# A change to a kernel

A Trainium2 kernel in Tile. Each change is traced through the code before it is run; then its result is given, and at the end why.

## The inputs

From the reference program:

~~~python
D_MODEL = 1024
BATCH = 1
SEQ = 256
DEPTH = 2
N_MIXERS = 2
HEAD_DIM = 64
N_HEADS = D_MODEL // HEAD_DIM
ATTN_WIDTH = N_HEADS * HEAD_DIM
ROPE_THETA = 10000.0
NORM_EPS = 1e-6
NSA_KV_HEADS = 2
NSA_GROUP = N_HEADS // NSA_KV_HEADS
NSA_KV_WIDTH = NSA_KV_HEADS * HEAD_DIM
NSA_BRANCHES = 3
CMP_LEN = 32
CMP_STRIDE = 16
CMP_HIDDEN = 256
SLC_LEN = 64
SLC_TOP = 16
WIN_LEN = 512
NSA_IN = ATTN_WIDTH + 6 * NSA_KV_WIDTH + ATTN_WIDTH + NSA_BRANCHES * N_HEADS
SLC_Q_BLOCK = 32
WIN_Q_BLOCK = 128
DIL_PATTERNS = ((128, 1), (512, 4), (2048, 16))
DIL_GROUP_HEADS = (N_HEADS - 2 * (N_HEADS // 3), N_HEADS // 3, N_HEADS // 3)
DIL_IN = 4 * ATTN_WIDTH
DIL_Q_BLOCK = 32
kernel_name = "hybrid_nsa_dilated_adaln_trunk"
_drawn_inputs = setup_inputs
def setup_inputs(seed: int = 0) -> dict:
    key = jax.random.key(seed)
    ks = jax.random.split(key, 16)
    n_a = len(range(0, DEPTH, N_MIXERS))
    n_b = len(range(1, DEPTH, N_MIXERS))
    D = D_MODEL
    def nrm(k, shape, s):
        return jax.random.normal(k, shape, jnp.float32) * s
    return {
        "x": nrm(ks[0], (BATCH, SEQ, D), 1.0),
        "c": nrm(ks[1], (BATCH, D), 1.0),
        "norm_g": 1.0 + nrm(ks[2], (DEPTH, D), 0.05),
        "ada_w": nrm(ks[3], (DEPTH, D, 3 * D), 0.5 * D ** -0.5),
        "ada_b": nrm(ks[4], (DEPTH, 3 * D), 0.02),
        "nsa_w_in": nrm(ks[5], (n_a, D, NSA_IN), D ** -0.5),
        "nsa_pe_k": nrm(ks[6], (n_a, CMP_LEN, HEAD_DIM), 0.1),
        "nsa_pe_v": nrm(ks[7], (n_a, CMP_LEN, HEAD_DIM), 0.1),
        "nsa_ck_w1": nrm(ks[8], (n_a, CMP_LEN * HEAD_DIM, CMP_HIDDEN), (CMP_LEN * HEAD_DIM) ** -0.5),
        "nsa_ck_w2": nrm(ks[9], (n_a, CMP_HIDDEN, HEAD_DIM), CMP_HIDDEN ** -0.5),
        "nsa_cv_w1": nrm(ks[10], (n_a, CMP_LEN * HEAD_DIM, CMP_HIDDEN), (CMP_LEN * HEAD_DIM) ** -0.5),
        "nsa_cv_w2": nrm(ks[11], (n_a, CMP_HIDDEN, HEAD_DIM), CMP_HIDDEN ** -0.5),
        "nsa_w_out": nrm(ks[12], (n_a, ATTN_WIDTH, D), ATTN_WIDTH ** -0.5),
        "dil_w_in": nrm(ks[13], (n_b, D, DIL_IN), D ** -0.5),
        "dil_w_out": nrm(ks[14], (n_b, ATTN_WIDTH, D), ATTN_WIDTH ** -0.5),
        "final_g": 1.0 + nrm(ks[15], (D,), 0.05),
    }
def setup_inputs(seed=0):
    import zlib
    import numpy as np
    out = dict(_drawn_inputs(seed))
    spreads = {}
    factors = {'norm_g': 5.12,
     'ada_b': 4.402,
     'nsa_pe_k': 8.0,
     'nsa_pe_v': 8.0,
     'nsa_ck_w1': 4.085,
     'nsa_ck_w2': 4.026}
    for name, (base, spread) in spreads.items():
        noise = np.random.default_rng([zlib.crc32(name.encode()), seed]).standard_normal(out[name].shape)
        drawn = base * np.exp(spread * noise) if base else spread * noise
        out[name] = jnp.asarray(drawn.astype(out[name].dtype))
    for name, factor in factors.items():
        out[name] = (out[name] * factor).astype(out[name].dtype)
    return out
~~~

## The kernel

This version passes the check below.

~~~python
import math
from contextlib import ExitStack
import concourse.bass as bass
import concourse.tile as tile
from concourse import mybir
from concourse._compat import with_exitstack
F32 = mybir.dt.float32
F32R = mybir.dt.float32r
AF = mybir.ActivationFunctionType
ALU = mybir.AluOpType
AX = mybir.AxisListType
T, D, NH, DH = 256, 1024, 16, 64
EPS = 1e-6
NEG = -1e30
CO = {}
_off = 0
for _n, _w in (("ident", 128), ("rope", 256), ("causal", 256), ("g0", 256), ("g1", 256), ("g2", 256),
               ("cmask", 32), ("bd", 8), ("sel", 32), ("ginv", 3), ("gsel", 512)):
    CO[_n] = (_off, _off + _w)
    _off += _w
CW = _off
GRP = (0, 6, 11, 16)
def const_table():
    import numpy as np
    t = np.zeros((128, CW), np.float32)
    def put(n, a):
        t[:, CO[n][0]:CO[n][1]] = a.reshape(128, -1)
    put("ident", np.eye(128, dtype=np.float32))
    half = DH // 2
    inv = np.float32(10000.0) ** (-np.arange(half, dtype=np.float32) / np.float32(half))
    ang = np.arange(T, dtype=np.float32)[:, None] * inv[None, :]
    co, si = np.cos(ang), np.sin(ang)
    tab = np.concatenate([co, co, -si, si], axis=1).reshape(2, 128, 128)
    put("rope", np.ascontiguousarray(tab.transpose(1, 0, 2)))
    q = np.arange(128)[:, None] + 128
    s = np.arange(256)[None, :]
    d = q - s
    neg = np.float32(NEG)
    zero = np.float32(0)
    put("causal", np.where(d >= 0, zero, neg))
    put("g0", np.where((d >= 0) & (d <= 128), zero, neg))
    put("g1", np.where((d >= 0) & (d % 4 == 0), zero, neg))
    put("g2", np.where((d >= 0) & (d % 16 == 0), zero, neg))
    tt = (np.arange(128)[:, None, None] + 128 * np.arange(2)[None, :, None])
    n = np.arange(16)[None, None, :]
    put("cmask", np.where((16 * n + 31 <= tt) & (n < 15), zero, neg))
    p = np.arange(128)[:, None]
    put("bd", (p // 16 == np.arange(8)[None, :]).astype(np.float32))
    put("sel", (p % 32 == np.arange(32)[None, :]).astype(np.float32))
    put("ginv", np.broadcast_to(np.array([1 / 6, 1 / 5, 1 / 5], np.float32), (128, 3)))
    gs = np.zeros((128, 4, 128), np.float32)
    for j, (a, b) in enumerate(((0, 0), (1, 1), (1, 2), (2, 2))):
        gs[a, j, :64] = 1
        gs[b, j, 64:] = 1
    put("gsel", gs)
    return t
@with_exitstack
def trunk_kernel(ctx: ExitStack, tc: tile.TileContext, x, c, norm_g, ada_w, ada_b, w_in, pe_k, pe_v,
                 ck1, ck2, cv1, cv2, w_out, dw_in, dw_out, final_g, consts, out):
    nc = tc.nc
    PS = bass.MemoryType.PSUM
    one = ctx.enter_context(tc.tile_pool(name="one", bufs=1))
    wk = ctx.enter_context(tc.tile_pool(name="wk", bufs=2))
    pp = ctx.enter_context(tc.tile_pool(name="pp", bufs=1, space=PS))
    ctx.enter_context(tc.manual_schedule(engines={mybir.EngineType.SP}))
    V, S, G, PE = nc.vector, nc.scalar, nc.gpsimd, nc.tensor
    uid = [0]
    BUFS = {"a4": 11, "hl4": 3, "w2": 7, "pt": 4, "raw": 5, "wh": 4, "wl": 4, "w1": 4, "sm": 8}
    def sb(shape, tag, dt=F32):
        uid[0] += 1
        return wk.tile(shape, dt, name=f"{tag}_{uid[0]}", tag=tag, bufs=BUFS[tag])
    def cst(shape, name, dt=F32):
        return one.tile(shape, dt, name=name)
    PB = {"lin": 3, "s": 2, "t": 2, "o": 1}
    def ps(tag, shape=(128, 512), dt=F32):
        uid[0] += 1
        return pp.tile(list(shape), dt, name=f"ps{tag}_{uid[0]}", tag=tag, bufs=PB[tag])
    def f32(ap):
        return ap.bitcast(F32)
    def split(raw, dve_share=0.25):
        h, l = sb(list(raw.shape), "wh", F32R), sb(list(raw.shape), "wl", F32R)
        S.activation(h, raw, AF.Copy)
        n = raw.shape[-1]
        a = int(round(n * dve_share / 16)) * 16
        if a:
            V.tensor_tensor(l[..., :a], raw[..., :a], f32(h[..., :a]), op=ALU.subtract)
        if a < n:
            G.tensor_tensor(l[..., a:], raw[..., a:], f32(h[..., a:]), op=ALU.subtract)
        return h, l
    vec = cst([72, 128], "vec")
    nc.sync.dma_start(vec[0:8, :], c.rearrange("o (k p) -> (o k) p", p=128))
    ct = cst([128, CW], "ct")
    nc.sync.dma_start(ct[:, 0:128], consts[:, 0:128])
    ident = ct[:, 0:128]
    nc.scalar.dma_start(vec[8:24, :], norm_g.rearrange("l (k p) -> (l k) p", p=128))
    nc.scalar.dma_start(vec[24:72, :], ada_b.rearrange("l (k p) -> (l k) p", p=128))
    xs = [cst([128, D], f"x{i}") for i in range(2)]
    for i in range(2):
        nc.sync.dma_start(xs[i], x[128 * i:128 * (i + 1), :])
    def cc(n, a=0, b=None):
        lo, hi = CO[n]
        return ct[:, lo + a:(hi if b is None else lo + b)]
    ones = cst([128, 128], "ones")
    V.memset(ones, 1.0)
    mhalf = cst([128, 1], "mhalf")
    V.memset(mhalf, -0.5)
    identr = cst([128, 128], "identr", F32R)
    V.tensor_copy(identr, ident)
    adav = ada_w.rearrange("l (k p) (s n) -> l p k s n", p=128, s=3)
    front = {}
    def load_front(k):
        rows = slice(128 * k, 128 * (k + 1))
        a = []
        for b in range(2):
            t_ = sb([128, 4, 2, 128], "a4")
            for s in range(2):
                nc.sync.dma_start(t_[:, :, s, :], adav[0, :, 4 * b:4 * b + 4, s, 128 * k:128 * (k + 1)])
            a.append(t_)
        r1 = sb([128, 944], "raw")
        nc.sync.dma_start(r1[:, 0:640], w_in[rows, 0:640])
        nc.sync.dma_start(r1[:, 640:688], w_in[rows, 2816:2864])
        nc.sync.dma_start(r1[:, 688:944], w_in[rows, 1024:1280])
        r2 = sb([128, 512], "raw")
        nc.sync.dma_start(r2, w_in[rows, 1280:1792])
        front[k] = a, r1, r2
    pv = ps("t")
    PE.transpose(pv[:, 0:72], vec, ident[0:72, 0:72])
    vT = cst([128, 72], "vT")
    V.tensor_copy(vT, pv[:, 0:72])
    cs = cst([128, 8], "cs")
    ce = cst([128, 8], "ce")
    S.activation(ce, vT[:, 0:8], AF.Exp, scale=-1.0)
    V.tensor_scalar(ce, ce, 1.0, None, op0=ALU.add)
    V.reciprocal(ce, ce)
    V.tensor_tensor(cs, ce, vT[:, 0:8], op=ALU.mult)
    b1 = cst([128, 2, 8], "b1")
    for l in range(2):
        V.tensor_scalar(b1[:, l, :], vT[:, 24 + 24 * l + 8:24 + 24 * l + 16], 1.0, None, op0=ALU.add)
    def bshift(l, k):
        return vT[:, 24 + 24 * l + k:24 + 24 * l + k + 1]
    def gcol(l, k):
        return vT[:, 8 + 8 * l + k:8 + 8 * l + k + 1]
    Acol = cst([128, 2, 8], "Acol")
    Bcol = cst([128, 2, 8], "Bcol")
    def normed(xt):
        t_ = sb([128, D], "a4")
        ss = sb([128, 4], "sm")
        S.activation(t_, xt, AF.Square, accum_out=ss[:, 0:1])
        G.tensor_scalar(ss[:, 1:2], ss[:, 0:1], 1.0 / D, EPS, op0=ALU.mult, op1=ALU.add)
        G.tensor_tensor(ss[:, 2:3], ss[:, 1:2], mhalf, op=ALU.pow)
        return t_, ss[:, 2:3]
    hHt = cst([128, 8, T], "hH", F32R)
    hLt = cst([128, 8, T], "hL", F32R)
    xnT = [sb([128, 4, T], "a4") for _ in range(2)]
    xn = []
    for i in range(2):
        t_, r = normed(xs[i])
        V.tensor_scalar(t_, xs[i], r, None, op0=ALU.mult)
        xn.append(t_)
    for kk in range(4):
        p = ps("t")
        for j in range(2):
            for i in range(2):
                PE.transpose(p[:, j * 256 + i * 128:j * 256 + (i + 1) * 128],
                             xn[i][:, (2 * kk + j) * 128:(2 * kk + j + 1) * 128], ident)
        S.activation(xnT[kk // 2][:, 2 * (kk % 2):2 * (kk % 2) + 2, :], p.rearrange("p (a b) -> p a b", a=2), AF.Copy)
    acc = {}
    for i in range(2):
        acc["A", i] = ps("lin")
    acc["B", 0] = ps("lin")
    acc["B", 1] = ps("o")
    for i in range(2):
        acc["C", i] = ps("s")
    for k in range(8):
        load_front(k)
    for k in range(8):
        a, r1, r2 = front[k]
        g = sb([128, 2, 128], "w1")
        V.tensor_scalar(g, a[0][:, 0], cs[:, 0:1], None, op0=ALU.mult)
        for r in range(1, 8):
            V.scalar_tensor_tensor(g, a[r // 4][:, r % 4], cs[:, r:r + 1], g, op0=ALU.mult, op1=ALU.add)
        pc = ps("t")
        for s in range(2):
            PE.matmul(pc[:, s:s + 1], g[:, s, :], ones[:, 0:1], start=True, stop=True)
        V.tensor_scalar(Bcol[:, 0, k:k + 1], pc[:, 0:1], bshift(0, k), None, op0=ALU.add)
        V.tensor_scalar(Acol[:, 0, k:k + 1], pc[:, 1:2], b1[:, 0, k:k + 1], gcol(0, k), op0=ALU.add, op1=ALU.mult)
        hf = sb([128, T], "w1")
        V.tensor_scalar(hf, xnT[k // 4][:, k % 4, :], Acol[:, 0, k:k + 1], Bcol[:, 0, k:k + 1],
                        op0=ALU.mult, op1=ALU.add)
        S.activation(hHt[:, k, :], hf, AF.Copy)
        V.tensor_tensor(hLt[:, k, :], hf, f32(hHt[:, k, :]), op=ALU.subtract)
        w1h, w1l = split(r1, 0.0)
        w2h, w2l = split(r2, 0.0)
        for n, wh, wl, lo, hi in (("A", w1h, w1l, 0, 512), ("B", w1h, w1l, 512, 944), ("C", w2h, w2l, 0, 512)):
            for i in range(2):
                tk = slice(128 * i, 128 * (i + 1))
                o = acc[n, i][:, 0:hi - lo]
                PE.matmul(o, hHt[:, k, tk], wh[:, lo:hi], start=(k == 0), stop=False)
                PE.matmul(o, hLt[:, k, tk], wh[:, lo:hi], start=False, stop=False)
                PE.matmul(o, hHt[:, k, tk], wl[:, lo:hi], start=False, stop=(k == 7))
    nc.sync.dma_start(ct[:, 128:CW], consts[:, 128:CW])
    def load_chunk(w, lo, hi):
        ts = []
        for b in range(4):
            r = sb([128, 2, hi - lo], "raw")
            nc.sync.dma_start(r, w[256 * b:256 * (b + 1), lo:hi].rearrange("(k p) n -> p k n", p=128))
            ts.append(r)
        return ts
    def lin_tok(ts, n, share=0.25):
        hs = [split(r, share) for r in ts]
        for i in range(2):
            o = ps("lin")[:, 0:n]
            tk = slice(128 * i, 128 * (i + 1))
            for k in range(8):
                h, l = hs[k // 2]
                kk = k % 2
                PE.matmul(o, hHt[:, k, tk], h[:, kk, :], start=(k == 0), stop=False)
                PE.matmul(o, hLt[:, k, tk], h[:, kk, :], start=False, stop=False)
                PE.matmul(o, hHt[:, k, tk], l[:, kk, :], start=False, stop=(k == 7))
            yield o
    def split_chunk(ts, share=0.25):
        return [split(r, share) for r in ts]
    def lin_feat(hs, b):
        o = ps("lin")[:, 0:T]
        cb = slice(128 * b, 128 * (b + 1))
        for k in range(8):
            h, l = hs[k // 2]
            kk = k % 2
            PE.matmul(o, h[:, kk, cb], hHt[:, k, :], start=(k == 0), stop=False)
            PE.matmul(o, h[:, kk, cb], hLt[:, k, :], start=False, stop=False)
            PE.matmul(o, l[:, kk, cb], hHt[:, k, :], start=False, stop=(k == 7))
        return o
    def rope(src, i, n):
        lo = CO["rope"][0] + 128 * i
        cosb = ct[:, lo:lo + 64][:, None, :].to_broadcast([128, n, 64])
        s0 = ct[:, lo + 64:lo + 96][:, None, :].to_broadcast([128, n, 32])
        s1 = ct[:, lo + 96:lo + 128][:, None, :].to_broadcast([128, n, 32])
        t1 = sb([128, n, 64], "w2")
        t2 = sb([128, n, 64], "w2")
        V.tensor_tensor(t1, src, cosb, op=ALU.mult)
        V.tensor_tensor(t2[:, :, 0:32], src[:, :, 32:64], s0, op=ALU.mult)
        V.tensor_tensor(t2[:, :, 32:64], src[:, :, 0:32], s1, op=ALU.mult)
        G.tensor_tensor(t1, t1, t2, op=ALU.add)
        return t1
    def q_stack(src, i, n, dst):
        qf = rope(src, i, n)
        hl = sb([128, n, 128], "hl4", F32R)
        S.activation(hl[:, :, 0:64], qf, AF.Copy)
        G.tensor_tensor(hl[:, :, 64:128], qf, f32(hl[:, :, 0:64]), op=ALU.subtract)
        for a, m, d in dst:
            p = ps("t", dt=F32R).rearrange("p (a b) -> p a b", a=4)
            for j in range(m):
                PE.transpose(p[:, j, :], hl[:, a + j, :], identr)
            V.tensor_copy(d[:, :, 128 * i:128 * (i + 1)], f32(p[:, 0:m, :]))
    def k_stack(src, i, n, dst):
        kf = rope(src, i, n)
        kb = kf[:, :, None, :].to_broadcast([128, n, 2, 64])
        kh = sb([128, n, 2, 64], "hl4", F32R)
        kl = sb([128, n, 2, 64], "hl4", F32R)
        S.activation(kh, kb, AF.Copy)
        G.tensor_tensor(kl, kb, f32(kh), op=ALU.subtract)
        for a, dH, dL in dst:
            for srct, d, eng in ((kh, dH, 0), (kl, dL, 1)):
                p = ps("t", dt=F32R).rearrange("p (a b) -> p a b", a=4)
                for j in range(4):
                    PE.transpose(p[:, j, :], srct[:, a + j].rearrange("p a b -> p (a b)"), identr)
                d = d[:, :, 128 * i:128 * (i + 1)]
                if eng:
                    S.activation(d, f32(p), AF.Copy)
                else:
                    V.tensor_copy(d, f32(p))
    gHt = cst([128, 8, T], "gH", F32R)
    gLt = cst([128, 8, T], "gL", F32R)
    qst = [sb([128, 4, T], "a4", F32R) for _ in range(4)]
    kHH = sb([128, 2, 2, T], "a4", F32R)
    kLL = sb([128, 2, 2, T], "a4", F32R)
    qpT = [sb([128, 4, T], "a4") for _ in range(2)]
    v0 = cst([128, 2, 2, 2, 64], "v0")
    ge = cst([128, 2, NH, 3], "ge")
    AK = [cst([128, 2, 288], f"ak{j}") for j in range(2)]
    for j in range(2):
        G.memset(AK[j][:, :, 255:288], 0.0)
    cd = [sb([128, 4, 2, 64], "w2") for i in range(2)]
    def q_plain(src, i, n, pr):
        qp = sb([128, n, 64], "w2")
        S.activation(qp, src, AF.Copy)
        a = 0
        while a < n // 2:
            pa = pr + a
            m = min(n // 2 - a, 4 - pa % 4)
            p = ps("t").rearrange("p (a b) -> p a b", a=4)
            for j in range(m):
                PE.transpose(p[:, j, :], qp[:, 2 * (a + j):2 * (a + j) + 2, :].rearrange("p a b -> p (a b)"), ident)
            S.activation(qpT[pa // 4][:, pa % 4:pa % 4 + m, 128 * i:128 * (i + 1)], p[:, 0:m, :], AF.Copy)
            a += m
    for i in range(2):
        B = acc["B", i]
        q2 = B[:, 0:128].rearrange("p (h d) -> p h d", d=64)
        S.activation(ge[:, i].rearrange("p a b -> p (a b)"), B[:, 128:176], AF.Exp, scale=-1.0)
        V.tensor_scalar(ge[:, i], ge[:, i], 1.0, None, op0=ALU.add)
        S.activation(cd[i], B[:, 176:432].rearrange("p (a d) -> p a d", d=64)[:, :, None, :].to_broadcast([128, 4, 2, 64]),
                     AF.Copy)
        q_plain(q2, i, 2, 4)
        q_stack(q2, i, 2, [(0, 2, qst[2][:, 0:2, :])])
    for i in range(2):
        C = acc["C", i].rearrange("p (s kv g d) -> p s kv g d", s=2, kv=2, g=2)
        S.activation(v0[:, i], C[:, :, 1], AF.Copy)
        kt = sb([128, 4, 64], "w2")
        S.activation(kt.rearrange("p (s g) d -> p s g d", s=2), C[:, :, 0], AF.Copy)
        k_stack(kt, i, 4, [(0, kHH.rearrange("p s g t -> p (s g) t"), kLL.rearrange("p s g t -> p (s g) t"))])
    for i in range(2):
        A = acc["A", i].rearrange("p (h d) -> p h d", d=64)
        q_plain(A, i, 8, 0)
        q_stack(A, i, 8, [(0, 4, qst[0]), (4, 4, qst[1])])
    for i, o in enumerate(lin_tok(load_chunk(w_in, 640, 1024), 384)):
        q6 = o.rearrange("p (h d) -> p h d", d=64)
        q_plain(q6, i, 6, 5)
        q_stack(q6, i, 6, [(0, 2, qst[2][:, 2:4, :]), (2, 4, qst[3])])
    def load_w1(w):
        ts = []
        for b in range(4):
            r = sb([128, 4, 256], "raw")
            nc.sync.dma_start(r, w[512 * b:512 * (b + 1), :].rearrange("(k p) n -> p k n", p=128))
            ts.append(r)
        return ts
    pe2 = cst([32, 128], "pe2")
    nc.scalar.dma_start(pe2[0:16, :], pe_k.rearrange("(j r) d -> j (r d)", r=2))
    nc.scalar.dma_start(pe2[16:32, :], pe_v.rearrange("(j r) d -> j (r d)", r=2))
    w2d = cst([128, 2, 2, 64], "w2d")
    w2v = cst([128, 2, 64], "w2v")
    ck2v = ck2.rearrange("(b p) d -> p b d", p=128)
    for j in range(2):
        nc.scalar.dma_start(w2d[:, :, j, :], ck2v)
    nc.scalar.dma_start(w2v, cv2.rearrange("(b p) d -> p b d", p=128))
    w1 = [load_w1(ck1), load_w1(cv1)]
    pt = ps("t")
    PE.transpose(pt[:, 0:32], pe2, ident[0:32, 0:32])
    peT = cst([128, 2, 16], "peT")
    V.tensor_copy(peT, pt[:, 0:32].rearrange("p (a b) -> p a b", a=2))
    h1T = ps("o").rearrange("p (kv b m) -> p kv b m", kv=2, b=8)
    for kv in range(2):
        p = ps("t").rearrange("p (g t) -> p g t", g=2)
        for g in range(2):
            for i in range(2):
                PE.transpose(p[:, g, 128 * i:128 * (i + 1)], cd[i][:, 2 * kv + g].rearrange("p a b -> p (a b)"), ident)
        S.activation(AK[kv][0:64, :, 0:256], p[0:64], AF.Copy)
        S.activation(AK[kv][64:128, :, 0:255], p[64:128, :, 1:256], AF.Copy)
        blk = sb([128, 16, 2, 16], "w2")
        av = AK[kv].rearrange("p g (n s r) -> p g n s r", s=8, r=2)
        for b in range(2):
            src = av[:, :, b:16 + b, :, 0].rearrange("p g n s -> p s g n")
            for g in range(2):
                V.tensor_tensor(blk[:, 8 * b:8 * b + 8, g], src[:, :, g],
                                peT[:, kv, 8 * b:8 * b + 8][:, :, None].to_broadcast([128, 8, 16]), op=ALU.add)
        ph = ps("s")
        for j in range(16):
            q = j % 4
            PE.matmul(ph[32 * q:32 * q + 32, 0:256], blk[:, j].rearrange("p a b -> p (a b)"),
                      w1[kv][j // 4][:, j % 4, :], start=(j < 4), stop=(j >= 12), skip_group_check=True)
        h1 = sb([128, 256], "w1")
        S.activation(h1, ph[:, 0:256], AF.Copy)
        for b in range(2):
            PE.matmul(h1T[:, kv, b, 0:32], h1[:, 128 * b:128 * (b + 1)], cc("sel"), start=True, stop=True)
    hv = h1T[:, :, 0:2, :]
    e1 = cst([128, 2, 2, 32], "e1")
    sl = cst([128, 2, 2, 32], "sl")
    S.activation(e1, hv, AF.Exp, scale=-1.0)
    V.tensor_scalar(e1, e1, 1.0, None, op0=ALU.add)
    V.reciprocal(e1, e1)
    V.tensor_tensor(sl, hv, e1, op=ALU.mult)
    svd = sb([128, 4, 8, 16], "w2")
    G.tensor_copy(svd, sl[:, 1].rearrange("p b (g n) -> p (b g) n", g=2)[:, :, None, :].to_broadcast([128, 4, 8, 16]))
    pk = ps("t")
    for b in range(2):
        PE.matmul(pk[:, 0:32], w2d[:, b].rearrange("p a d -> p (a d)"), sl[:, 0, b, :], start=(b == 0), stop=(b == 1))
    kbd = cst([128, 2, 32], "kbd")
    G.memset(kbd, 0.0)
    for j in range(2):
        V.tensor_copy(kbd[64 * j:64 * j + 64, :, 16 * j:16 * j + 16],
                      pk[64 * j:64 * j + 64, 0:32].rearrange("p (g n) -> p g n", g=2))
    vbd = sb([128, 2, 8, 64], "a4")
    for g in range(2):
        pvv = ps("o")
        for b in range(2):
            PE.matmul(pvv[:, 0:64], svd[:, 2 * b + g].rearrange("p a b -> p (a b)"), w2v[:, b, :],
                      start=(b == 0), stop=(b == 1))
        V.tensor_tensor(vbd[:, g], pvv[:, 0:64][:, None, :].to_broadcast([128, 8, 64]),
                        cc("bd")[:, :, None].to_broadcast([128, 8, 64]), op=ALU.mult)
    pcT = cst([128, 2, T], "pcT")
    for i in range(2):
        tk = slice(128 * i, 128 * (i + 1))
        p = ps("s")
        for a in range(8):
            PE.matmul(p[:, 32 * a:32 * a + 32], qpT[a // 4][:, a % 4, tk], kbd[:, a // 4, :], start=True, stop=True)
        sc = sb([128, 16, 16], "w1")
        pvw = p[:, 0:256].rearrange("p (h n) -> p h n", h=16)
        V.scalar_tensor_tensor(sc, pvw, 0.125, cc("cmask", 16 * i, 16 * i + 16)[:, None, :].to_broadcast([128, 16, 16]),
                               op0=ALU.mult, op1=ALU.add)
        mx = sb([128, 4, 16], "sm")
        V.tensor_reduce(mx[:, 0], sc, axis=AX.X, op=ALU.max)
        V.tensor_scalar(mx[:, 0], mx[:, 0], -1e29, None, op0=ALU.max)
        V.tensor_tensor(sc, sc, mx[:, 0][:, :, None].to_broadcast([128, 16, 16]), op=ALU.subtract)
        S.activation(sc, sc, AF.Exp)
        V.tensor_reduce(mx[:, 1], sc, axis=AX.X, op=ALU.add)
        V.tensor_scalar(mx[:, 1], mx[:, 1], 0.5, None, op0=ALU.max)
        V.tensor_tensor(mx[:, 2], mx[:, 1], ge[:, i, :, 0], op=ALU.mult)
        V.reciprocal(mx[:, 3], mx[:, 2])
        V.tensor_tensor(sc, sc, mx[:, 3][:, :, None].to_broadcast([128, 16, 16]), op=ALU.mult)
        p = ps("t")
        for g in range(2):
            PE.transpose(p[:, 128 * g:128 * g + 128], sc[:, 8 * g:8 * g + 8, :].rearrange("p a b -> p (a b)"), ident)
        S.activation(pcT[:, :, tk], p[:, 0:256].rearrange("p (g t) -> p g t", g=2), AF.Copy)
    causal = cc("causal")
    zr = [sb([128, 4, T], "a4") for _ in range(2)]
    def z0_block(hs, p):
        o = lin_feat(hs, p % 4)
        th = sb([128, T], "w1")
        S.activation(th, o, AF.Tanh, scale=0.5)
        V.scalar_tensor_tensor(zr[p // 4][:, p % 4, :], th, 1.0, o, op0=ALU.add, op1=ALU.mult)
    def pair0(pr):
        g = pr // 4
        for i in range(2):
            W = 128 * (i + 1)
            tk = slice(128 * i, 128 * (i + 1))
            nb = i + 1
            am = sb([128, 2, 2], "sm")
            den = sb([128, 2, 2], "sm")
            pts = []
            for hh in range(2):
                h = 2 * pr + hh
                sp = ps("s")[:, 0:2 * W].rearrange("p (s w) -> p s w", s=2)
                q_ = qst[h // 4][:, h % 4, tk]
                PE.matmul(sp, q_, kHH[:, :, g, 0:W], start=True, stop=False)
                PE.matmul(sp, q_, kLL[:, :, g, 0:W], start=False, stop=True)
                pt = sb([128, 2, 256], "pt")
                for s in range(2):
                    V.tensor_tensor_reduce(pt[:, s, 0:W], sp[:, s], causal[:, 256 - W:256], -0.125, 3e38,
                                           op0=ALU.add, op1=ALU.min, accum_out=am[:, hh, s:s + 1])
                    S.activation(pt[:, s, 0:W], pt[:, s, 0:W], AF.Exp, scale=-1.0, bias=am[:, hh, s:s + 1],
                                 accum_out=den[:, hh, s:s + 1])
                pts.append(pt)
            rr = sb([128, 2, 2], "sm")
            V.tensor_tensor(rr, den, ge[:, i, 2 * pr:2 * pr + 2, 1:3], op=ALU.mult)
            V.reciprocal(rr, rr)
            o = ps("o")
            for hh in range(2):
                pt = pts[hh]
                for s in range(2):
                    G.tensor_scalar(pt[:, s, 0:W], pt[:, s, 0:W], rr[:, hh, s:s + 1], 0.0, op0=ALU.mult, op1=ALU.add)
                p = ps("t").rearrange("p (a b) -> p a b", a=4)
                for s in range(2):
                    for b in range(nb):
                        PE.transpose(p[:, nb * s + b, :], pt[:, s, 128 * b:128 * (b + 1)], ident)
                pT = sb([128, 4, 128], "w2")
                if hh:
                    S.activation(pT[:, 0:2 * nb], p[:, 0:2 * nb], AF.Copy)
                else:
                    V.tensor_copy(pT[:, 0:2 * nb], p[:, 0:2 * nb])
                for s in range(2):
                    for b in range(nb):
                        PE.matmul(o[64 * hh:64 * hh + 64, 0:128], v0[:, b, s, g, :], pT[:, nb * s + b, :],
                                  start=(s == 0 and b == 0), stop=False, skip_group_check=True)
            PE.matmul(o[:, 0:128], vbd[:, g, 2 * (pr % 4):2 * (pr % 4) + 2, :].rearrange("p a d -> p (a d)"),
                      pcT[:, g, tk], start=False, stop=True, skip_group_check=True)
            gf = sb([128, 128], "w1")
            V.scalar_tensor_tensor(gf, o[:, 0:128], 0.5, zr[pr // 4][:, pr % 4, tk], op0=ALU.mult, op1=ALU.mult)
            S.activation(gHt[:, pr, tk], gf, AF.Copy)
            V.tensor_tensor(gLt[:, pr, tk], gf, f32(gHt[:, pr, tk]), op=ALU.subtract)
    def gemv(l, lo):
        g = sb([128, 512], "w2")
        for b in range(4):
            r = sb([128, 2, 512], "raw")
            nc.sync.dma_start(r, ada_w[l, 256 * b:256 * (b + 1), lo:lo + 512].rearrange("(k p) n -> p k n", p=128))
            for kk in range(2):
                k = 2 * b + kk
                if k == 0:
                    V.tensor_scalar(g, r[:, kk], cs[:, 0:1], None, op0=ALU.mult)
                else:
                    V.scalar_tensor_tensor(g, r[:, kk], cs[:, k:k + 1], g, op0=ALU.mult, op1=ALU.add)
        return g
    def bcast_row(dst, row):
        nc.sync.dma_start(dst, bass.AP(tensor=row.tensor, offset=row.offset, ap=[[0, 128], [1, D]]))
    gate = cst([128, D], "gate")
    def make_gate(l, n):
        if n == 0:
            bcast_row(gate, ada_b[l, 2 * D:3 * D])
        g = gemv(l, 2048 + 512 * n)
        p = ps("lin")
        PE.matmul(p, ones, g, start=True, stop=True)
        cols = slice(512 * n, 512 * (n + 1))
        V.tensor_tensor(gate[:, cols], p, gate[:, cols], op=ALU.add)
    def make_AB(l, q):
        g = gemv(l, 512 * q)
        p = ps("lin")
        for j in range(4):
            PE.matmul(p[:, j:j + 1], g[:, 128 * j:128 * (j + 1)], ones[:, 0:1], start=True, stop=True)
        kk = slice(4 * (q % 2), 4 * (q % 2) + 4)
        lo = 24 + 24 * l + 4 * q
        if q < 2:
            V.tensor_tensor(Bcol[:, l, kk], p[:, 0:4], vT[:, lo:lo + 4], op=ALU.add)
        else:
            V.tensor_tensor(Acol[:, l, kk], p[:, 0:4], b1[:, l, kk], op=ALU.add)
            V.tensor_tensor(Acol[:, l, kk], Acol[:, l, kk], vT[:, 8 * l + 4 * q:8 * l + 4 * q + 4], op=ALU.mult)
    for pr in range(8):
        if pr % 4 == 0:
            zh = split_chunk(load_chunk(w_in, 1792 + 128 * pr, 1792 + 128 * pr + 512))
        z0_block(zh, pr)
        pair0(pr)
        if pr < 2:
            make_gate(0, pr)
        elif pr < 6:
            make_AB(1, pr - 2)
    def out_proj(w, after):
        oacc = {(n, i): ps("s" if (n, i) == (1, 1) else "lin") for i in range(2) for n in range(2)}
        def step(k, i):
            h, lo = hs[k]
            tk = slice(128 * i, 128 * (i + 1))
            for n in range(2):
                cols = slice(512 * n, 512 * (n + 1))
                o = oacc[n, i]
                PE.matmul(o, gHt[:, k, tk], h[:, cols], start=(k == 0), stop=False)
                PE.matmul(o, gLt[:, k, tk], h[:, cols], start=False, stop=False)
                PE.matmul(o, gHt[:, k, tk], lo[:, cols], start=False, stop=(k == 7))
        hs = {}
        for k in range(8):
            r = sb([128, D], "raw")
            nc.sync.dma_start(r, w[128 * k:128 * (k + 1), :])
            hs[k] = split(r, 0.5)
            step(k, 0)
            if k < 4:
                step(k, 1)
        for i in range(2):
            if i:
                for k in range(4, 8):
                    step(k, 1)
            for n in range(2):
                cols = slice(512 * n, 512 * (n + 1))
                t_ = sb([128, 512], "w2")
                V.tensor_tensor(t_, oacc[n, i], gate[:, cols], op=ALU.mult)
                V.tensor_tensor(xs[i][:, cols], xs[i][:, cols], t_, op=ALU.add)
            after(i)
    def norm1(i):
        t_, r = normed(xs[i])
        V.tensor_scalar(t_, xs[i], r, None, op0=ALU.mult)
        tk = slice(128 * i, 128 * (i + 1))
        for kk in range(2):
            p = ps("t").rearrange("p (a b) -> p a b", a=4)
            for j in range(4):
                k = 4 * kk + j
                PE.transpose(p[:, j, :], t_[:, 128 * k:128 * (k + 1)], ident)
            for j in range(4):
                k = 4 * kk + j
                hf = sb([128, 128], "w1")
                V.tensor_scalar(hf, p[:, j, :], Acol[:, 1, k:k + 1], Bcol[:, 1, k:k + 1], op0=ALU.mult, op1=ALU.add)
                S.activation(hHt[:, k, tk], hf, AF.Copy)
                V.tensor_tensor(hLt[:, k, tk], hf, f32(hHt[:, k, tk]), op=ALU.subtract)
    out_proj(w_out, norm1)
    o32 = [sb([128, 4, T], "a4") for _ in range(2)]
    am1 = cst([128, 2, NH], "am1")
    den1 = cst([128, 2, NH], "den1")
    def proj1(lo):
        for o in lin_tok(load_chunk(dw_in, lo, lo + 512), 512):
            yield o.rearrange("p (h d) -> p h d", d=64)
    def heads1(cq):
        kh = [sb([128, 4, T], "a4", F32R) for _ in range(2)]
        kl = [sb([128, 4, T], "a4", F32R) for _ in range(2)]
        for i, o in enumerate(proj1(1024 + 512 * cq)):
            k_stack(o, i, 8, [(0, kh[0], kl[0]), (4, kh[1], kl[1])])
        qq = [sb([128, 4, T], "a4", F32R) for _ in range(2)]
        for i, o in enumerate(proj1(512 * cq)):
            q_stack(o, i, 8, [(0, 4, qq[0]), (4, 4, qq[1])])
        v1 = sb([128, 2, 8, 64], "a4")
        for i, o in enumerate(proj1(2048 + 512 * cq)):
            S.activation(v1[:, i], o, AF.Copy)
        for ph in range(4):
            pr = 4 * cq + ph
            for i in range(2):
                W = 128 * (i + 1)
                nb = i + 1
                tk = slice(128 * i, 128 * (i + 1))
                pt = sb([128, 2, 256], "pt")
                rr = sb([128, 2], "sm")
                for hh in range(2):
                    hl = 2 * ph + hh
                    h = 2 * pr + hh
                    gi = 0 if h < GRP[1] else (1 if h < GRP[2] else 2)
                    mk = cc(f"g{gi}")
                    sp = ps("s")[:, 0:W]
                    PE.matmul(sp, qq[hl // 4][:, hl % 4, tk], kh[hl // 4][:, hl % 4, 0:W], start=True, stop=False)
                    PE.matmul(sp, qq[hl // 4][:, hl % 4, tk], kl[hl // 4][:, hl % 4, 0:W], start=False, stop=True)
                    V.tensor_tensor_reduce(pt[:, hh, 0:W], sp, mk[:, 256 - W:256], -0.125, 3e38, op0=ALU.add,
                                           op1=ALU.min, accum_out=am1[:, i, h:h + 1])
                    S.activation(pt[:, hh, 0:W], pt[:, hh, 0:W], AF.Exp, scale=-1.0, bias=am1[:, i, h:h + 1],
                                 accum_out=den1[:, i, h:h + 1])
                V.reciprocal(rr, den1[:, i, 2 * pr:2 * pr + 2])
                for hh in range(2):
                    G.tensor_scalar(pt[:, hh, 0:W], pt[:, hh, 0:W], rr[:, hh:hh + 1], 0.0, op0=ALU.mult, op1=ALU.add)
                p = ps("t").rearrange("p (a b) -> p a b", a=4)
                for hh in range(2):
                    for b in range(nb):
                        PE.transpose(p[:, nb * hh + b, :], pt[:, hh, 128 * b:128 * (b + 1)], ident)
                pT = sb([128, 4, 128], "w2")
                if i:
                    S.activation(pT[:, 0:2 * nb], p[:, 0:2 * nb], AF.Copy)
                else:
                    V.tensor_copy(pT[:, 0:2 * nb], p[:, 0:2 * nb])
                o = ps("o")
                for hh in range(2):
                    for b in range(nb):
                        PE.matmul(o[64 * hh:64 * hh + 64, 0:128], v1[:, b, 2 * ph + hh, :], pT[:, nb * hh + b, :],
                                  start=(b == 0), stop=(b == nb - 1), skip_group_check=True)
                S.activation(o32[pr // 4][:, pr % 4, tk], o[:, 0:128], AF.Copy)
    heads1(0)
    make_gate(1, 0)
    make_gate(1, 1)
    heads1(1)
    alT = cst([3, T], "alT")
    pal = ps("t")
    for i in range(2):
        a = sb([128, 2, 16], "sm")
        w_ = sb([128, 16], "sm")
        V.tensor_reduce(w_[:, 0:1], am1[:, i], axis=AX.X, op=ALU.min)
        S.activation(a[:, 0], am1[:, i], AF.Exp, scale=-1.0, bias=w_[:, 0:1])
        V.tensor_tensor(a[:, 1], a[:, 0], den1[:, i], op=ALU.mult)
        for gi in range(3):
            V.tensor_reduce(w_[:, 4 + gi:5 + gi], a[:, 1, GRP[gi]:GRP[gi + 1]], axis=AX.X, op=ALU.add)
        V.tensor_tensor(w_[:, 8:11], w_[:, 4:7], cc("ginv"), op=ALU.mult)
        V.tensor_reduce(w_[:, 1:2], w_[:, 8:11], axis=AX.X, op=ALU.add)
        V.reciprocal(w_[:, 2:3], w_[:, 1:2])
        V.tensor_scalar(w_[:, 12:15], w_[:, 8:11], w_[:, 2:3], 3.0, op0=ALU.mult, op1=ALU.mult)
        PE.transpose(pal[0:3, 128 * i:128 * (i + 1)], w_[:, 12:15], ident)
    V.tensor_copy(alT, pal[0:3, 0:T])
    aB = cst([128, 4, T], "aB")
    for half in range(2):
        p = ps("t").rearrange("p (a t) -> p a t", a=2)
        for j in range(2):
            PE.matmul(p[:, j, :], ct[0:3, CO["gsel"][0] + 128 * (2 * half + j):CO["gsel"][0] + 128 * (2 * half + j + 1)],
                      alT, start=True, stop=True)
        S.activation(aB[:, 2 * half:2 * half + 2, :], p, AF.Copy, scale=0.5)
    PG = (0, 0, 0, 1, 1, 2, 3, 3)
    for pr in range(8):
        if pr % 4 == 0:
            zh = split_chunk(load_chunk(dw_in, 3072 + 128 * pr, 3072 + 128 * pr + 512))
        o = lin_feat(zh, pr % 4)
        th = sb([128, T], "w1")
        S.activation(th, o, AF.Tanh, scale=0.5)
        V.scalar_tensor_tensor(th, th, 1.0, o, op0=ALU.add, op1=ALU.mult)
        ao = sb([128, T], "w1")
        G.tensor_tensor(ao, o32[pr // 4][:, pr % 4, :], aB[:, PG[pr], :], op=ALU.mult)
        V.tensor_tensor(th, th, ao, op=ALU.mult)
        S.activation(gHt[:, pr, :], th, AF.Copy)
        V.tensor_tensor(gLt[:, pr, :], th, f32(gHt[:, pr, :]), op=ALU.subtract)
    fg = sb([128, D], "a4")
    bcast_row(fg, final_g)
    def finish(i):
        y, r = normed(xs[i])
        V.scalar_tensor_tensor(y, xs[i], r, fg, op0=ALU.mult, op1=ALU.mult)
        nc.sync.dma_start(out[0, 128 * i:128 * (i + 1), :], y)
    out_proj(dw_out, finish)
_INS = ["x", "c", "norm_g", "ada_w", "ada_b", "nsa_w_in", "nsa_pe_k", "nsa_pe_v", "nsa_ck_w1", "nsa_ck_w2",
        "nsa_cv_w1", "nsa_cv_w2", "nsa_w_out", "dil_w_in", "dil_w_out", "final_g"]
_DROP = {"x", "nsa_w_in", "nsa_pe_k", "nsa_pe_v", "nsa_ck_w1", "nsa_ck_w2", "nsa_cv_w1", "nsa_cv_w2", "nsa_w_out",
         "dil_w_in", "dil_w_out"}
_OUTS = [((1, 256, 1024), "float32")]
def build_program(arrays_only=False, **inputs):
    import numpy as _np
    arrays = {}
    for name in _INS:
        a = _np.ascontiguousarray(inputs[name])
        if name in _DROP:
            a = a[0]
        arrays[f"in_{name}_dram"] = a
    arrays["in_consts_dram"] = const_table()
    return arrays
def kernel(**inputs):
    import numpy as _np
    import concourse.bacc as _bacc
    import concourse.tile as _tile
    from concourse import mybir as _mybir
    from concourse.bass_utils import run_bass_kernel_spmd as _run
    nc = _bacc.Bacc("TRN2", target_bir_lowering=False, num_devices=1)
    arrays = build_program(**inputs)
    args = [nc.dram_tensor(n, a.shape, _mybir.dt.from_np(a.dtype), kind="ExternalInput").ap()
            for n, a in arrays.items()]
    for i, (shape, dtype) in enumerate(_OUTS):
        args.append(nc.dram_tensor(f"out_{i}_dram", shape, _mybir.dt.from_np(_np.dtype(dtype)),
                                   kind="ExternalOutput").ap())
    with _tile.TileContext(nc) as tc:
        trunk_kernel(tc, *args)
    r = _run(nc, [arrays], core_ids=[0])
    got = tuple(r.results[0][f"out_{i}_dram"] for i in range(len(_OUTS)))
    return got[0]
~~~

## The check

Each version is built for the chip and then run in the instruction-level simulator with its race detector on. The run must end, and the outputs must be finite and agree with the reference within bounds. A version can fail by a data race, a semaphore race, a deadlock, NaN or inf, wrong values, a read of memory that it has not written, or a refusal by the build. The simulator fills memory that was never written with NaN and refuses most reads of bytes that still belong to an earlier tile. Tile gives a tile its slot at its first write; tiles of one tag take their slots in the order in which the code first writes them, while other ready work may be reordered; a deadlock over slots is found when the kernel is built.

## Change 1, to the kernel above

~~~diff
--- before.py
+++ after.py
@@ -65,7 +65,7 @@
     ctx.enter_context(tc.manual_schedule(engines={mybir.EngineType.SP}))
     V, S, G, PE = nc.vector, nc.scalar, nc.gpsimd, nc.tensor
     uid = [0]
-    BUFS = {"a4": 11, "hl4": 3, "w2": 7, "pt": 4, "raw": 5, "wh": 4, "wl": 4, "w1": 4, "sm": 8}
+    BUFS = {"a4": 11, "hl4": 3, "w2": 7, "pt": 4, "raw": 5, "wh": 4, "wl": 4, "w1": 6, "sm": 8}
     def sb(shape, tag, dt=F32):
         uid[0] += 1
         return wk.tile(shape, dt, name=f"{tag}_{uid[0]}", tag=tag, bufs=BUFS[tag])
@@ -175,13 +175,18 @@
         load_front(k)
     for k in range(8):
         a, r1, r2 = front[k]
-        g = sb([128, 2, 128], "w1")
-        V.tensor_scalar(g, a[0][:, 0], cs[:, 0:1], None, op0=ALU.mult)
-        for r in range(1, 8):
-            V.scalar_tensor_tensor(g, a[r // 4][:, r % 4], cs[:, r:r + 1], g, op0=ALU.mult, op1=ALU.add)
+        g = [sb([128, 2, 128], "w1") for _ in range(2)]
+        for r in range(4):
+            for b in range(2):
+                q = 4 * b + r
+                if r == 0:
+                    V.tensor_scalar(g[b], a[b][:, r], cs[:, q:q + 1], None, op0=ALU.mult)
+                else:
+                    V.scalar_tensor_tensor(g[b], a[b][:, r], cs[:, q:q + 1], g[b], op0=ALU.mult, op1=ALU.add)
         pc = ps("t")
         for s in range(2):
-            PE.matmul(pc[:, s:s + 1], g[:, s, :], ones[:, 0:1], start=True, stop=True)
+            for b in range(2):
+                PE.matmul(pc[:, s:s + 1], g[b][:, s, :], ones[:, 0:1], start=(b == 0), stop=(b == 1))
         V.tensor_scalar(Bcol[:, 0, k:k + 1], pc[:, 0:1], bshift(0, k), None, op0=ALU.add)
         V.tensor_scalar(Acol[:, 0, k:k + 1], pc[:, 1:2], b1[:, 0, k:k + 1], gcol(0, k), op0=ALU.add, op1=ALU.mult)
         hf = sb([128, T], "w1")
@@ -281,9 +286,7 @@
     for j in range(2):
         G.memset(AK[j][:, :, 255:288], 0.0)
     cd = [sb([128, 4, 2, 64], "w2") for i in range(2)]
-    def q_plain(src, i, n, pr):
-        qp = sb([128, n, 64], "w2")
-        S.activation(qp, src, AF.Copy)
+    def q_plain(qp, i, n, pr):
         a = 0
         while a < n // 2:
             pa = pr + a
@@ -293,29 +296,47 @@
                 PE.transpose(p[:, j, :], qp[:, 2 * (a + j):2 * (a + j) + 2, :].rearrange("p a b -> p (a b)"), ident)
             S.activation(qpT[pa // 4][:, pa % 4:pa % 4 + m, 128 * i:128 * (i + 1)], p[:, 0:m, :], AF.Copy)
             a += m
+    def q_copy(src, n):
+        qp = sb([128, n, 64], "w2")
+        S.activation(qp, src, AF.Copy)
+        return qp
+    qp0, qp8, kts = [], [], []
     for i in range(2):
         B = acc["B", i]
-        q2 = B[:, 0:128].rearrange("p (h d) -> p h d", d=64)
+        qp8.append(q_copy(B[:, 0:128].rearrange("p (h d) -> p h d", d=64), 2))
         S.activation(ge[:, i].rearrange("p a b -> p (a b)"), B[:, 128:176], AF.Exp, scale=-1.0)
         V.tensor_scalar(ge[:, i], ge[:, i], 1.0, None, op0=ALU.add)
         S.activation(cd[i], B[:, 176:432].rearrange("p (a d) -> p a d", d=64)[:, :, None, :].to_broadcast([128, 4, 2, 64]),
                      AF.Copy)
-        q_plain(q2, i, 2, 4)
-        q_stack(q2, i, 2, [(0, 2, qst[2][:, 0:2, :])])
-    for i in range(2):
+    for i in range(2):
+        qp0.append(q_copy(acc["A", i].rearrange("p (h d) -> p h d", d=64), 8))
         C = acc["C", i].rearrange("p (s kv g d) -> p s kv g d", s=2, kv=2, g=2)
-        S.activation(v0[:, i], C[:, :, 1], AF.Copy)
         kt = sb([128, 4, 64], "w2")
-        S.activation(kt.rearrange("p (s g) d -> p s g d", s=2), C[:, :, 0], AF.Copy)
-        k_stack(kt, i, 4, [(0, kHH.rearrange("p s g t -> p (s g) t"), kLL.rearrange("p s g t -> p (s g) t"))])
-    for i in range(2):
-        A = acc["A", i].rearrange("p (h d) -> p h d", d=64)
-        q_plain(A, i, 8, 0)
-        q_stack(A, i, 8, [(0, 4, qst[0]), (4, 4, qst[1])])
-    for i, o in enumerate(lin_tok(load_chunk(w_in, 640, 1024), 384)):
-        q6 = o.rearrange("p (h d) -> p h d", d=64)
+        V.tensor_copy(kt.rearrange("p (s g) d -> p s g d", s=2), C[:, :, 0])
+        kts.append(kt)
+        V.tensor_copy(v0[:, i], C[:, :, 1])
+    zh = split_chunk(load_chunk(w_in, 1792, 2304))
+    qrest = load_chunk(w_in, 640, 1024)
+    for i in range(2):
+        k_stack(kts[i], i, 4, [(0, kHH.rearrange("p s g t -> p (s g) t"), kLL.rearrange("p s g t -> p (s g) t"))])
+    for i in range(2):
+        q_stack(qp0[i], i, 8, [(0, 4, qst[0]), (4, 4, qst[1])])
+        q_plain(qp0[i], i, 8, 0)
+    zr = [sb([128, 4, T], "a4") for _ in range(2)]
+    def z0_block(hs, p):
+        o = lin_feat(hs, p % 4)
+        th = sb([128, T], "w1")
+        S.activation(th, o, AF.Tanh, scale=0.5)
+        V.scalar_tensor_tensor(zr[p // 4][:, p % 4, :], th, 1.0, o, op0=ALU.add, op1=ALU.mult)
+    for p_ in range(4):
+        z0_block(zh, p_)
+    for i in range(2):
+        q_stack(qp8[i], i, 2, [(0, 2, qst[2][:, 0:2, :])])
+        q_plain(qp8[i], i, 2, 4)
+    for i, o in enumerate(lin_tok(qrest, 384)):
+        q6 = q_copy(o.rearrange("p (h d) -> p h d", d=64), 6)
+        q_stack(q6, i, 6, [(0, 2, qst[2][:, 2:4, :]), (2, 4, qst[3])])
         q_plain(q6, i, 6, 5)
-        q_stack(q6, i, 6, [(0, 2, qst[2][:, 2:4, :]), (2, 4, qst[3])])
     def load_w1(w):
         ts = []
         for b in range(4):
@@ -411,12 +432,6 @@
             PE.transpose(p[:, 128 * g:128 * g + 128], sc[:, 8 * g:8 * g + 8, :].rearrange("p a b -> p (a b)"), ident)
         S.activation(pcT[:, :, tk], p[:, 0:256].rearrange("p (g t) -> p g t", g=2), AF.Copy)
     causal = cc("causal")
-    zr = [sb([128, 4, T], "a4") for _ in range(2)]
-    def z0_block(hs, p):
-        o = lin_feat(hs, p % 4)
-        th = sb([128, T], "w1")
-        S.activation(th, o, AF.Tanh, scale=0.5)
-        V.scalar_tensor_tensor(zr[p // 4][:, p % 4, :], th, 1.0, o, op0=ALU.add, op1=ALU.mult)
     def pair0(pr):
         g = pr // 4
         for i in range(2):
@@ -452,10 +467,7 @@
                     for b in range(nb):
                         PE.transpose(p[:, nb * s + b, :], pt[:, s, 128 * b:128 * (b + 1)], ident)
                 pT = sb([128, 4, 128], "w2")
-                if hh:
-                    S.activation(pT[:, 0:2 * nb], p[:, 0:2 * nb], AF.Copy)
-                else:
-                    V.tensor_copy(pT[:, 0:2 * nb], p[:, 0:2 * nb])
+                S.activation(pT[:, 0:2 * nb], p[:, 0:2 * nb], AF.Copy)
                 for s in range(2):
                     for b in range(nb):
                         PE.matmul(o[64 * hh:64 * hh + 64, 0:128], v0[:, b, s, g, :], pT[:, nb * s + b, :],
@@ -465,18 +477,18 @@
             gf = sb([128, 128], "w1")
             V.scalar_tensor_tensor(gf, o[:, 0:128], 0.5, zr[pr // 4][:, pr % 4, tk], op0=ALU.mult, op1=ALU.mult)
             S.activation(gHt[:, pr, tk], gf, AF.Copy)
-            V.tensor_tensor(gLt[:, pr, tk], gf, f32(gHt[:, pr, tk]), op=ALU.subtract)
+            G.tensor_tensor(gLt[:, pr, tk], gf, f32(gHt[:, pr, tk]), op=ALU.subtract)
     def gemv(l, lo):
-        g = sb([128, 512], "w2")
+        g = [sb([128, 512], "w2") for _ in range(2)]
         for b in range(4):
             r = sb([128, 2, 512], "raw")
             nc.sync.dma_start(r, ada_w[l, 256 * b:256 * (b + 1), lo:lo + 512].rearrange("(k p) n -> p k n", p=128))
             for kk in range(2):
                 k = 2 * b + kk
-                if k == 0:
-                    V.tensor_scalar(g, r[:, kk], cs[:, 0:1], None, op0=ALU.mult)
+                if b == 0:
+                    V.tensor_scalar(g[kk], r[:, kk], cs[:, k:k + 1], None, op0=ALU.mult)
                 else:
-                    V.scalar_tensor_tensor(g, r[:, kk], cs[:, k:k + 1], g, op0=ALU.mult, op1=ALU.add)
+                    V.scalar_tensor_tensor(g[kk], r[:, kk], cs[:, k:k + 1], g[kk], op0=ALU.mult, op1=ALU.add)
         return g
     def bcast_row(dst, row):
         nc.sync.dma_start(dst, bass.AP(tensor=row.tensor, offset=row.offset, ap=[[0, 128], [1, D]]))
@@ -486,14 +498,16 @@
             bcast_row(gate, ada_b[l, 2 * D:3 * D])
         g = gemv(l, 2048 + 512 * n)
         p = ps("lin")
-        PE.matmul(p, ones, g, start=True, stop=True)
+        for b in range(2):
+            PE.matmul(p, ones, g[b], start=(b == 0), stop=(b == 1))
         cols = slice(512 * n, 512 * (n + 1))
         V.tensor_tensor(gate[:, cols], p, gate[:, cols], op=ALU.add)
     def make_AB(l, q):
         g = gemv(l, 512 * q)
         p = ps("lin")
         for j in range(4):
-            PE.matmul(p[:, j:j + 1], g[:, 128 * j:128 * (j + 1)], ones[:, 0:1], start=True, stop=True)
+            for b in range(2):
+                PE.matmul(p[:, j:j + 1], g[b][:, 128 * j:128 * (j + 1)], ones[:, 0:1], start=(b == 0), stop=(b == 1))
         kk = slice(4 * (q % 2), 4 * (q % 2) + 4)
         lo = 24 + 24 * l + 4 * q
         if q < 2:
@@ -502,9 +516,10 @@
             V.tensor_tensor(Acol[:, l, kk], p[:, 0:4], b1[:, l, kk], op=ALU.add)
             V.tensor_tensor(Acol[:, l, kk], Acol[:, l, kk], vT[:, 8 * l + 4 * q:8 * l + 4 * q + 4], op=ALU.mult)
     for pr in range(8):
-        if pr % 4 == 0:
-            zh = split_chunk(load_chunk(w_in, 1792 + 128 * pr, 1792 + 128 * pr + 512))
-        z0_block(zh, pr)
+        if pr == 2:
+            zh = split_chunk(load_chunk(w_in, 2304, 2816))
+            for p_ in range(4, 8):
+                z0_block(zh, p_)
         pair0(pr)
         if pr < 2:
             make_gate(0, pr)
@@ -559,7 +574,7 @@
     am1 = cst([128, 2, NH], "am1")
     den1 = cst([128, 2, NH], "den1")
     def proj1(lo):
-        for o in lin_tok(load_chunk(dw_in, lo, lo + 512), 512):
+        for o in lin_tok(load_chunk(dw_in, lo, lo + 512), 512, 0.6):
             yield o.rearrange("p (h d) -> p h d", d=64)
     def heads1(cq):
         kh = [sb([128, 4, T], "a4", F32R) for _ in range(2)]
@@ -640,7 +655,7 @@
     PG = (0, 0, 0, 1, 1, 2, 3, 3)
     for pr in range(8):
         if pr % 4 == 0:
-            zh = split_chunk(load_chunk(dw_in, 3072 + 128 * pr, 3072 + 128 * pr + 512))
+            zh = split_chunk(load_chunk(dw_in, 3072 + 128 * pr, 3072 + 128 * pr + 512), 0.6)
         o = lin_feat(zh, pr % 4)
         th = sb([128, T], "w1")
         S.activation(th, o, AF.Tanh, scale=0.5)
~~~

### Trace

**Step 1. The diff, hunk by hunk.**
- `BUFS`: tag `w1` goes from 4 to 6 slots. `w2` stays at 7, `a4` at 11 and `raw` at 5.
- Front loop: `g` becomes two `w1` tiles, and the `pc` columns become two-matmul groups.
- `q_plain` loses its copy, and `q_copy` makes a `w2` tile.
- The B, A and C evacuations are hoisted: lists `qp8`, `qp0`, `kts` (all `w2`), with `kt` and `v0` copied on VectorE.
- The gate chunk `zh` and `qrest` are loaded early; `zr` and `z0_block` move up.
- `pair0`: the `pT` copy is always on ScalarE, and `gLt` is written on GpSimd.
- `gemv` returns two `w2` tiles; `make_gate` and `make_AB` accumulate them.
- The `pr` loop runs blocks 4 to 7 at `pr == 2`. The split share becomes 0.6 in two places.

**Step 2. Does the larger `w1` fit in SBUF?** The tags use bufs times the largest tile, in bytes per partition.
- `a4`: `[128, 4, 256]` F32 is 4096 × 11 = 45056.
- `hl4`: `[128, 8, 128]` is 4096 × 3 = 12288.
- `w2`: 512 floats, 2048 × 7 = 14336.
- `pt`: 2048 × 4 = 8192.
- `raw`: `[128, D]` is 4096 × 5 = 20480.
- `wh` and `wl`: 4096 × 4 each, 32768 together.
- `w1`: 256 floats, 1024 × 6 = 6144 (before: 4096).
- `sm`: `mx` has 64 floats, 256 × 8 = 2048.

The `wk` sum is 141312; before the change it was 139264.

**Step 3. The `one` pool.** `CW` = 128 + 256 + 256 + 768 + 32 + 8 + 32 + 3 + 512 = 1995, so `ct` takes 7980, or 8000 rounded to 32.
- `vec` 512, `ct` 8000, `x0` and `x1` 8192, `ones` 512, `identr` 512: 17728.
- `hH`, `hL`, `gH`, `gL`: 32768, running 50496.
- `v0` 2048, `ge` 384, `ak0` and `ak1` 4608: running 57536.
- `gate` 4096, `pcT` 2048, `kbd` 256, `aB` 4096, `alT` 1024, `w2d` 1024, `w2v` 512: running 70592.
- `mhalf` 32 rounded, `vT` 288, `cs` and `ce` 64, `b1`, `Acol` and `Bcol` 192, `pe2` 512, `peT` 128, `e1` and `sl` 1024, `am1` and `den1` 256: 2496, total 73088.

Before: 73088 + 139264 = 212352. After: 214400. The Trainium skill's SBUF page gives 224 KiB active less 16 KiB of descriptor scratch, about 208 KiB, which is 212992. The earlier version fits with 640 bytes left. The new one is 1408 bytes over. No pool is closed early: both are entered on `ctx` and live to the end. `"w1": 6` therefore asks for space that is not there.

**Step 4. Front loop.** Per `k` the `w1` tiles are `g[0]`, `g[1]`, `hf`. For `k = 0`, `b = 0` takes rows `q` = 0 to 3 of `a[0]` and `b = 1` takes `q` = 4 to 7 of `a[1]`, the old rows. Column `s = 0` of `pc` is started and stopped before `s = 1` starts. The second `start` clears bits of a finished group, and its data stay. Values are right for `k = 0`, 4 and 7.

**Step 5. `w2` slots in the hoisted copies.** Can the seven slots hold the lists? First writes in code order:
1. `qp8[0]`
2. `cd[0]`
3. `qp8[1]`
4. `cd[1]`
5. `qp0[0]`
6. `kt` for `i = 0`
7. `qp0[1]`
8. `kt` for `i = 1`

The eighth needs a release. `cd` is read last in the compression block, far below. `qp8[i]` is read by its `q_stack` after `z0_block`. `qp0[0]` is read by `q_stack(qp0[0], ...)`, whose `rope` writes `t1` and `t2`, also `w2`. The first `kt` is read by `k_stack(kts[0], ...)`, where `t1 = sb([128, n, 64], "w2")` is written as `rope` reads `src`. Those `t1` and `t2` come ninth and tenth in the tag's order.

So `kts[1]` waits for a release, and every release sits behind a `w2` tile that comes after `kts[1]`. `q_plain(qp0[0])` alone writes no `w2` tile, but it does not free `qp0[0]`, because `q_stack` reads that tile too. This is a closed cycle, on any order of the ready work. It is a second certain fault, should the space have sufficed.

**Step 6. `a4`, `raw` and PSUM.** `qst` 4, `kHH`, `kLL`, `qpT` 2, `zr` 2 and `vbd` make exactly 11. `zr[1]` is first written at `pr == 2`, after `vbd`, and still fits. `raw` takes four `zh` tiles and then `qrest`; the `zh` splits free theirs into the four `wh` and `wl` slots. The `lin` banks held by A and B0 are freed once `q_copy`, `ge` and `cd` have read them, so nothing new blocks in PSUM.

**Step 7. Operands.** `V.tensor_copy(kt...)` and `V.tensor_copy(v0...)` read PSUM on VectorE and write SBUF, which is legal. `G.tensor_tensor(gLt...)` reads `gf` and `gHt`, both SBUF, so GpSimd stays off PSUM. `rope` now reads SBUF `w2` tiles, which `q_copy` or the `kt` copy wrote.

**Step 8. `gemv` and the `pr` loop.** `kk = 0` sums even `k` and `kk = 1` sums odd `k`; at `b = 0` each tile gets its first write from `V.tensor_scalar`. The matmul pair adds them. For `make_AB`, the `j` groups run one after another in one bank. At `pr = 2` and `3`, `zr[0]` blocks 2 and 3 are already written; at `pr = 4`, `zr[1]` was written at `pr == 2`. Columns 1792 to 2304 and 2304 to 2816 match the old chunks. The 0.6 share gives `a` = 304 of 512, a legal cut.

**Step 9. Weighing.** Two faults hold on every schedule: 214400 bytes against 212992, and the eight-tile cycle over seven `w2` slots. Both belong to the build. The pool size follows from tags, shapes and `bufs` alone, while the cycle shows only as slots are handed out inside a placed pool. The space refusal is thus expected first. The page says "≈208 KiB", so if the builder grants a little more, the deadlock is what would be met. The forecast is a refusal for lack of space.

Verdict before the run: the build refuses it (chance of passing: 2 in 100).

### Result

The version was refused by the build.

~~~text
ValueError: Not enough space for pool "wk" with 138 kb per partition, max_allocated=0 in MemoryType.SB. There was 136.46875 kb per partition left
  Pool allocated at kernel.py:63
  line 704, in kernel: trunk_kernel(tc, *args)
~~~

## Trying a fix

Steps 2, 3 and 9 found the refusal: pool "wk" wants 138 kb (141312 bytes), 136.46875 kb (139744) is left, and `"w1": 6` supplied the 2048 bytes too many. For step 5's eight tiles over seven `w2` slots, `cd` and `qp0` are to move into the four equal, still idle `pt` slots.

~~~diff
--- before.py
+++ after.py
@@ -66,5 +66,5 @@
     V, S, G, PE = nc.vector, nc.scalar, nc.gpsimd, nc.tensor
     uid = [0]
-    BUFS = {"a4": 11, "hl4": 3, "w2": 7, "pt": 4, "raw": 5, "wh": 4, "wl": 4, "w1": 6, "sm": 8}
+    BUFS = {"a4": 11, "hl4": 3, "w2": 7, "pt": 4, "raw": 5, "wh": 4, "wl": 4, "w1": 4, "sm": 8}
     def sb(shape, tag, dt=F32):
         uid[0] += 1
@@ -286,5 +286,5 @@
     for j in range(2):
         G.memset(AK[j][:, :, 255:288], 0.0)
-    cd = [sb([128, 4, 2, 64], "w2") for i in range(2)]
+    cd = [sb([128, 4, 2, 64], "pt") for i in range(2)]
     def q_plain(qp, i, n, pr):
         a = 0
@@ -297,6 +297,6 @@
             S.activation(qpT[pa // 4][:, pa % 4:pa % 4 + m, 128 * i:128 * (i + 1)], p[:, 0:m, :], AF.Copy)
             a += m
-    def q_copy(src, n):
-        qp = sb([128, n, 64], "w2")
+    def q_copy(src, n, tag="w2"):
+        qp = sb([128, n, 64], tag)
         S.activation(qp, src, AF.Copy)
         return qp
@@ -310,5 +310,5 @@
                      AF.Copy)
     for i in range(2):
-        qp0.append(q_copy(acc["A", i].rearrange("p (h d) -> p h d", d=64), 8))
+        qp0.append(q_copy(acc["A", i].rearrange("p (h d) -> p h d", d=64), 8, "pt"))
         C = acc["C", i].rearrange("p (s kv g d) -> p s kv g d", s=2, kv=2, g=2)
         kt = sb([128, 4, 64], "w2")
~~~

The pool returns to 139264 bytes, 480 under the limit. `cd` and `qp0` fill the four `pt` slots and are last read before `pair0` writes that tag. In `w2`, two `qp8` and two `kts` tiles plus `t1` and `t2` make six of seven. Four `w1` slots hold `g[0]`, `g[1]` and `hf`. What remains is an order of waits across `a4`, `raw` and PSUM that the count misses; none is seen, so a pass is likely. Chance of passing: 88 in 100.

The patched version passed the check.

The run confirms that the version with both repairs builds and passes; it was not run on a chip. "the 2048 bytes too many" is wrong: 2048 was the addition, and the pool was 1568 over. The patch cures the refusal and gives up the two extra `w1` slots; the hoists stay. The moves of `cd` and `qp0` to `pt` were not tested alone, so their need rests on step 5's count.

## Why change 1 failed

A pool must fit, whole, in the bytes that are left when it is placed, and its size is each tag's slots times its largest tile. The message gives the need and the space left, and the sum over the tags matches its 138 kb. Two more slots of 1024 bytes broke it: `wk` was 1568 bytes too large. Before the change the pool took 139264 bytes, and the four-slot `w1` kept it under the limit with 480 to spare. No other line of the change enlarges a pool.

On a chip. The build refuses this version, so no program exists and nothing reaches a chip.

The trace in hindsight. The forecast was right, by the true cause. Steps 2 and 3 decided it, and step 2's 141312 is exact.

False in step 3: "640 bytes left" (480) and "1408 bytes over" (1568). Step 9's "against 212992" fails likewise: 73088 plus the reported 139744 is 212832. The trace took the page's approximate 208 KiB as the limit; where the other 160 bytes go is not printed. Step 7's "`rope` now reads SBUF `w2` tiles" is too wide: `heads1` still passes PSUM.

The result settles step 9's order: space is refused first. Step 5's eight first writes over seven `w2` slots recount correctly, but no run met that cycle. The patched version lacks it, since `cd` and `qp0` left `w2`.

To carry over. When a change raises a tag's slot count in a nearly full SBUF, add up every pool in bytes, tags times slots times largest tile plus the constants, and distrust an approximate limit when the margin is a few hundred bytes.
